# A change to a kernel

A Trainium2 kernel in Tile for eight cores. Each change is traced through the code before it is run; then its result is given, and at the end why.

## The inputs

From the reference program:

~~~python
D_MODEL = 1024
BATCH = 1
SEQ = 4096
DEPTH = 1
CHUNK = 64
N_MIXERS = 2
N_POOL_LAYERS = (DEPTH + N_MIXERS - 1) // N_MIXERS
N_GLA_LAYERS = DEPTH // N_MIXERS
POOL_WIDTH = D_MODEL
POOL_WINDOWS = (2, 4, 8, 16)
POOL_GROUPS = len(POOL_WINDOWS)
POOL_GROUP_DIM = POOL_WIDTH // POOL_GROUPS
GLA_HEADS = 4
GLA_KEY_WIDTH = D_MODEL // 2
GLA_VALUE_WIDTH = D_MODEL
GLA_HEAD_K = GLA_KEY_WIDTH // GLA_HEADS
GLA_HEAD_V = GLA_VALUE_WIDTH // GLA_HEADS
GLA_GATE_RANK = 16
GLA_GATE_NORMALIZER = 16.0
GLA_IN_WIDTH = 2 * GLA_KEY_WIDTH + 2 * GLA_VALUE_WIDTH + GLA_GATE_RANK
RMS_EPS = 1e-6
kernel_name = "hybrid_pool_gla_streaming_trunk"
_drawn_inputs = setup_float32
def setup_float32(seed: int = 0) -> dict:
    key = jax.random.key(0)
    ks = jax.random.split(key, 16)
    nrm = jax.random.normal
    f32 = jnp.float32
    NP, NG = N_POOL_LAYERS, N_GLA_LAYERS
    return {
        "x": nrm(ks[0], (BATCH, SEQ, D_MODEL), f32),
        "norm_w": 1.0 + 0.02 * nrm(ks[1], (DEPTH, D_MODEL), f32),
        "pool_in_w": nrm(ks[2], (NP, D_MODEL, 2 * POOL_WIDTH), f32) * D_MODEL ** -0.5,
        "pool_group_w": nrm(ks[3], (NP, POOL_GROUPS, POOL_GROUP_DIM, POOL_GROUP_DIM), f32) * POOL_GROUP_DIM ** -0.5,
        "pool_group_b": 0.02 * nrm(ks[4], (NP, POOL_GROUPS, POOL_GROUP_DIM), f32),
        "pool_scale": 1.0 + 0.1 * nrm(ks[5], (NP, POOL_WIDTH), f32),
        "pool_out_w": nrm(ks[6], (NP, POOL_WIDTH, D_MODEL), f32) * POOL_WIDTH ** -0.5,
        "gla_in_w": nrm(ks[7], (NG, D_MODEL, GLA_IN_WIDTH), f32) * D_MODEL ** -0.5,
        "gla_gk_w": nrm(ks[8], (NG, GLA_GATE_RANK, GLA_KEY_WIDTH), f32) * GLA_GATE_RANK ** -0.5,
        "gla_gk_b": 0.02 * nrm(ks[9], (NG, GLA_KEY_WIDTH), f32),
        "gla_head_norm_w": 1.0 + 0.02 * nrm(ks[10], (NG, GLA_HEAD_V), f32),
        "gla_out_w": nrm(ks[11], (NG, GLA_VALUE_WIDTH, D_MODEL), f32) * GLA_VALUE_WIDTH ** -0.5,
        "final_norm_w": 1.0 + 0.02 * nrm(ks[12], (D_MODEL,), f32),
    }
def setup_float32(seed=0):
    import zlib
    import numpy as np
    out = dict(_drawn_inputs(seed))
    spreads = {}
    factors = {'norm_w': 3.958, 'pool_group_b': 5.392, 'final_norm_w': 2.888}
    for name, (base, spread) in spreads.items():
        noise = np.random.default_rng([zlib.crc32(name.encode()), seed]).standard_normal(out[name].shape)
        drawn = base * np.exp(spread * noise) if base else spread * noise
        out[name] = __import__('jax').numpy.asarray(drawn.astype(out[name].dtype))
    for name, factor in factors.items():
        out[name] = (out[name] * factor).astype(out[name].dtype)
    return out
def setup_inputs():
    return {k: jnp.asarray(v).astype(jnp.bfloat16) for k, v in setup_float32(0).items()}
~~~

## The kernel

This version passes the check below.

~~~python
import numpy as np
import concourse.bass as bass
from concourse import masks, mybir
from concourse.libnrt import ArmIdentity
from concourse.replica_groups import get_dma_mask_from_physical
F32 = mybir.dt.float32
BF16 = mybir.dt.bfloat16
ACT = mybir.ActivationFunctionType
ALU = mybir.AluOpType
ENG = mybir.EngineType
WINDOWS = (2, 4, 8, 16)
EPS = 1e-6
HALO = 16
ROWS = 512
D = 1024
N_ARM = 128
LINKS = (0, 3, 1, 2)
ORDER = (6, 7, 4, 5, 2, 3, 0, 1)
def input_shard_spec():
    return {"x": (None, ("core_a", "core_b", "hbm"), None)}
def core_table():
    t = np.zeros((8, 1 + 4 * 16), np.float32)
    for c in range(8):
        t[c, 0] = 0.0 if c == 0 else 1.0
        for g, w in enumerate(WINDOWS):
            for s in range(16):
                t[c, 1 + g * 16 + s] = w / min(s + 1, w) if c == 0 else 1.0
    return t
def mask_between(src, dst):
    return get_dma_mask_from_physical(src.rid * 8 + src.pnc, dst.rid * 8 + dst.pnc)
def kernel(tc, ins, outs):
    nc = tc.nc
    xr = ins["x"].rearrange("b (t p) d -> (b t) p d", p=128)
    dst = outs[0].rearrange("b (r t p) d -> t p (b r) d", t=4, p=128)
    in_rows = ins["pool_in_w"].rearrange("n d c -> (n d) c")
    in_w = ins["pool_in_w"].rearrange("n (k p) c -> p (n k) c", p=128)
    out_w = ins["pool_out_w"].rearrange("n (k p) c -> p (n k) c", p=128)
    g_w = ins["pool_group_w"].rearrange("n g (k p) c -> p (n g) k c", p=128)
    table = nc.inline_tensor(core_table(), name="core_table")
    where = {a.logical: a.pa for a in (ArmIdentity(k, n=N_ARM) for k in range(N_ARM))}
    with (
        tc.tile_pool(name="const", bufs=1) as cp,
        tc.tile_pool(name="work", bufs=2) as wp,
        tc.tile_pool(name="small", bufs=6) as sp,
        tc.psum_pool(name="ptr", bufs=2) as ptr,
        tc.psum_pool(name="pmm", bufs=6) as pmm,
        tc.manual_schedule(engines={ENG.PE, ENG.Activation, ENG.DVE, ENG.Pool, ENG.SP}),
    ):
        recv = cp.tile([128, 4, 7, D], BF16, name="recv")
        wf = cp.tile([128, 8, D], BF16, name="wf")
        hal = nc.dram_tensor("halos", [HALO, 8, D], BF16)[:]
        xs = [cp.tile([128, D], BF16, name=f"x{t}") for t in range(4)]
        xh = cp.tile([HALO, D], BF16, name="xh")
        idb = cp.tile([128, 128], BF16, name="idb")
        zero = cp.tile([128, 512], BF16, name="zero")
        wg = cp.tile([128, 8, D], BF16, name="wg")
        wo = cp.tile([128, 8, D], BF16, name="wo")
        ws = cp.tile([128, D], BF16, name="ws")
        mine = cp.tile([128, D], BF16, name="mine")
        gw = cp.tile([128, 4, 2, 256], BF16, name="gw")
        vecs = cp.tile([24, 128], BF16, name="vecs")
        vec = cp.tile([128, 24], F32, name="vec")
        nw, gb, sc = vec[:, 0:8], vec[:, 8:16], vec[:, 16:24]
        tab = cp.tile([128, 65], F32, name="tab")
        fw = cp.tile([128, D], BF16, name="fw")
        mhalf = cp.tile([128, 1], F32, name="mhalf")
        hT = cp.tile([128, 8, HALO + ROWS], BF16, name="hT")
        sg = cp.tile([128, 8, ROWS], BF16, name="sg")
        v = cp.tile([128, 8, HALO + ROWS], BF16, name="v")
        init = cp.tile([128, 8], F32, name="init")
        os_ = [cp.tile([128, D], BF16, name=f"o{t}") for t in range(4)]
        with tc.collective(
            replica_groups=[list(range(8))], shared_outs=[recv[:], wf[:], hal], sems=9
        ) as cc:
            nc.vector.memset(zero[:], 0.0)
            for t in range(2):
                nc.sync.dma_start(out=xs[t][:], in_=xr[t])
            nc.scalar.dma_start(out=vecs[0:8, :], in_=ins["norm_w"].rearrange("n (k p) -> (n k) p", p=128))
            nc.scalar.dma_start(out=vecs[8:16, :], in_=ins["pool_group_b"].rearrange("n g (k p) -> (n g k) p", p=128))
            nc.scalar.dma_start(out=vecs[16:24, :], in_=ins["pool_scale"].rearrange("n (k p) -> (n k) p", p=128))
            pid = nc.sync.partition_id()
            nc.sync.dma_start(out=ws[:], in_=in_rows[bass.ds(pid * 128, 128), 0:D])
            nc.sync.dma_start(out=gw[:], in_=g_w)
            nc.sync.dma_start(out=wg[:, :, 0:256], in_=in_w[:, :, D : D + 256])
            nc.sync.dma_start(out=xs[2][:], in_=xr[2])
            nc.sync.dma_start(out=wg[:, :, 256:512], in_=in_w[:, :, D + 256 : D + 512])
            nc.sync.dma_start(out=xs[3][:], in_=xr[3])
            for a in (512, 768):
                nc.sync.dma_start(out=wg[:, :, a : a + 256], in_=in_w[:, :, D + a : D + a + 256])
            nc.sync.dma_start(out=tab[:], in_=table[bass.ds(pid, 1), :].to_broadcast([128, 65]))
            masks.make_identity(nc, idb[:])
            nc.gpsimd.memset(mhalf[:], -0.5)
            warm = sp.tile([128, 1], BF16, name="warm")
            nc.scalar.activation(warm[:], zero[:, 0:1], ACT.Silu)
            pw = pmm.tile([128, 512], F32, name="pm")
            for _ in range(9):
                nc.tensor.matmul(pw[:], zero[:, 0:128], zero[:], start=True, stop=True)
            pv = ptr.tile([128, 8, 128], BF16, name="pt")
            nc.tensor.transpose(pv[:, 0, 0:24], vecs[:], idb[:24, :24])
            def stats(src, n, split):
                ss = sp.tile([128, 2], F32, name="ss")
                ms = sp.tile([128, 1], F32, name="ms")
                junk = wp.tile([128, D], BF16, name="junk")
                if split:
                    junk2 = wp.tile([128, 512], BF16, name="junk2")
                    nc.scalar.activation(
                        junk[:n, 0:512], src[:n, 0:512], ACT.Square, scale=1.0 / 32.0, accum_out=ss[:n, 0:1]
                    )
                    nc.vector.scalar_tensor_tensor(
                        junk2[:n],
                        src[:n, 512:],
                        1.0 / 1024.0,
                        src[:n, 512:],
                        ALU.mult,
                        ALU.mult,
                        accum_out=ss[:n, 1:2],
                    )
                    nc.vector.scalar_tensor_tensor(ms[:n], ss[:n, 0:1], EPS, ss[:n, 1:2], ALU.add, ALU.add)
                else:
                    nc.scalar.activation(junk[:n], src[:n], ACT.Square, scale=1.0 / 32.0, accum_out=ss[:n, 0:1])
                    nc.vector.tensor_scalar(ms[:n], ss[:n, 0:1], EPS, None, ALU.add)
                rs = sp.tile([128, 1], F32, name="rs")
                nc.gpsimd.tensor_tensor(rs[:n], ms[:n], mhalf[:n], ALU.pow)
                return rs
            def normalize(src, rs, n, mask):
                xn = wp.tile([128, D], BF16, name="xn")
                if mask is None:
                    nc.vector.tensor_scalar(xn[:n], src[:n], rs[:n], None, ALU.mult)
                else:
                    nc.vector.tensor_scalar(xn[:n], src[:n], rs[:n], mask[:n], ALU.mult, ALU.mult)
                pt = ptr.tile([128, 8, 128], BF16, name="pt")
                for k in range(8):
                    nc.tensor.transpose(pt[:, k, :n], xn[:n, k * 128 : (k + 1) * 128], idb[:n, :n])
                return pt
            def evacuate(pt, n, col):
                nc.vector.tensor_tensor(
                    hT[:, 0:4, col : col + n],
                    pt[:, 0:4, :n],
                    nw[:, 0:4].unsqueeze(2).to_broadcast([128, 4, n]),
                    ALU.mult,
                )
                for k in range(4, 8):
                    nc.scalar.activation(hT[:, k, col : col + n], pt[:, k, :n], ACT.Copy, scale=nw[:, k : k + 1])
            def gate(m, c0, n):
                pg = pmm.tile([128, 512], F32, name="pm")
                for k in range(8):
                    nc.tensor.matmul(
                        pg[:, :n],
                        wg[:, k, m * 128 : (m + 1) * 128],
                        hT[:, k, HALO + c0 : HALO + c0 + n],
                        start=k == 0,
                        stop=k == 7,
                    )
                nc.scalar.activation(sg[:, m, c0 : c0 + n], pg[:, :n], ACT.Silu)
            def scale_gate(m, c0, n):
                cols = slice(c0, c0 + n)
                nc.vector.tensor_scalar(sg[:, m, cols], sg[:, m, cols], sc[:, m : m + 1], None, ALU.mult)
            def fold_transpose():
                pt = ptr.tile([128, 8, 128], BF16, name="pt")
                for k in range(8):
                    nc.tensor.transpose(pt[:, k, :], ws[:, k * 128 : (k + 1) * 128], idb[:])
                wsT = wp.tile([128, 8, 128], BF16, name="wsT", bufs=1)
                nc.vector.tensor_copy(wsT[:, 0:4], pt[:, 0:4])
                nc.scalar.activation(wsT[:, 4:8], pt[:, 4:8], ACT.Copy)
                return wsT
            def fold_multiply(wsT):
                for h in range(2):
                    pf = pmm.tile([128, 512], F32, name="pm")
                    for gg in range(2):
                        g = 2 * h + gg
                        for k in range(2):
                            nc.tensor.matmul(
                                pf[:, gg * 256 : (gg + 1) * 256],
                                wsT[:, 2 * g + k, :],
                                gw[:, g, k, :],
                                start=k == 0,
                                stop=k == 1,
                            )
                    for gg in range(2):
                        g = 2 * h + gg
                        cols, src = slice(g * 256, (g + 1) * 256), pf[:, gg * 256 : (gg + 1) * 256]
                        if gg == 0:
                            nc.scalar.activation(mine[:, cols], src, ACT.Copy, scale=1.0 / WINDOWS[g])
                        else:
                            nc.vector.tensor_scalar(mine[:, cols], src, 1.0 / WINDOWS[g], None, ALU.mult)
                inc = cc.remote_dma_broadcast_einops(wf[:], mine[:], remote_sem=cc.sems[7], repeat="R p f -> S p R f")
                cc.wait_inc(cc.sems[7], inc, acquire=[wf[:]])
            def halo_exchange():
                inc = cc.remote_dma_broadcast_einops(
                    hal, xs[3][128 - HALO :, :], remote_sem=cc.sems[8], repeat="R p f -> S p R f"
                )
                cc.wait_inc(cc.sems[8], inc, acquire=[hal])
                nc.sync.dma_start(out=xh[:].unsqueeze(1), in_=hal[:, bass.ds((pid + 7) % 8, 1), :])
            sums, ys, zs = [], [], []
            def values(t, part, between=None):
                s0, s1 = t * 128, (t + 1) * 128
                e0, e1 = (0 if t == 0 else HALO + s0), HALO + s1
                if part == 0:
                    sums.append(wp.tile([128, 8, 128], F32, name="su"))
                    ys.append(wp.tile([128, 8, 128], BF16, name="y"))
                    zs.append(wp.tile([128, 8, 128], BF16, name="z"))
                su, y, z = sums[t], ys[t], zs[t]
                for i in range(4 * part, 4 * part + 4):
                    m = ORDER[i]
                    g, w = m // 2, WINDOWS[m // 2]
                    pv = pmm.tile([128, 512], F32, name="pm")
                    for k in range(8):
                        nc.tensor.matmul(
                            pv[:, : e1 - e0],
                            wf[:, k, m * 128 : (m + 1) * 128],
                            hT[:, k, e0:e1],
                            start=k == 0,
                            stop=k == 7,
                        )
                    nc.scalar.activation(v[:, m, e0:e1], pv[:, : e1 - e0], ACT.Copy)
                    here = v[:, m, HALO + s0 : HALO + s1]
                    if t == 0:
                        nc.vector.tensor_reduce(
                            init[:, m : m + 1], v[:, m, HALO - w : HALO], mybir.AxisListType.X, ALU.add
                        )
                        first = init[:, m : m + 1]
                    elif t == 1:
                        nc.vector.tensor_tensor(
                            init[:, m : m + 1], sums[0][:, m, 127:128], gb[:, m : m + 1], ALU.add
                        ) if g else None
                        first = init[:, m : m + 1]
                    else:
                        first = sums[t - 1][:, m, 127:128]
                    if g or t == 0:
                        nc.vector.tensor_tensor_scan(
                            su[:, m, :],
                            here,
                            v[:, m, HALO + s0 - w : HALO + s1 - w],
                            first,
                            ALU.add,
                            ALU.subtract,
                        )
                    else:
                        nc.vector.scalar_tensor_tensor(
                            z[:, m, :],
                            v[:, m, HALO + s0 - 1 : HALO + s1 - 1],
                            gb[:, m : m + 1],
                            here,
                            ALU.add,
                            ALU.subtract,
                        )
                    if i % 2 == 1:
                        ms = slice(m - 1, m + 1)
                        if t == 0:
                            nc.vector.tensor_tensor(
                                su[:, ms, 0:16],
                                su[:, ms, 0:16],
                                tab[:, 1 + g * 16 : 17 + g * 16].unsqueeze(1).to_broadcast([128, 2, 16]),
                                ALU.mult,
                            )
                        if g or t == 0:
                            nc.vector.scalar_tensor_tensor(
                                z[:, ms, :],
                                v[:, ms, HALO + s0 : HALO + s1],
                                -float(w),
                                su[:, ms, :],
                                ALU.mult,
                                ALU.add,
                            )
                        if t == 0:
                            for mm in (m - 1, m):
                                nc.vector.scalar_tensor_tensor(
                                    y[:, mm, :], z[:, mm, :], gb[:, mm : mm + 1], sg[:, mm, s0:s1], ALU.add, ALU.mult
                                )
                        else:
                            nc.vector.tensor_tensor(y[:, ms, :], z[:, ms, :], sg[:, ms, s0:s1], ALU.mult)
                    if between is not None and i % 4 == 1:
                        between()
            state = {}
            def project(t):
                h = wp.tile([128, D], F32, name="h")
                junk = wp.tile([128, D], BF16, name="junk")
                ss = sp.tile([128, 2], F32, name="ss")
                po = [pmm.tile([128, 512], F32, name="pm") for _ in range(2)]
                qs = [slice(0, 512), slice(512, 1024)]
                for part in range(2):
                    for q in range(2):
                        for i in range(6) if part == 0 else range(6, 8):
                            k = ORDER[i]
                            nc.tensor.matmul(po[q][:], ys[t][:, k, :], wo[:, k, qs[q]], start=i == 0, stop=i == 7)
                for q in range(2):
                    nc.vector.tensor_tensor(h[:, qs[q]], po[q][:], xs[t][:, qs[q]], ALU.add)
                    nc.scalar.activation(
                        junk[:, qs[q]], h[:, qs[q]], ACT.Square, scale=1.0 / 32.0, accum_out=ss[:, q : q + 1]
                    )
                state[t] = (h, ss)
            def finish(t):
                h, ss = state[t]
                o = os_[t]
                ms = sp.tile([128, 1], F32, name="ms")
                nc.vector.scalar_tensor_tensor(ms[:], ss[:, 0:1], EPS, ss[:, 1:2], ALU.add, ALU.add)
                rs = sp.tile([128, 1], F32, name="rs")
                nc.gpsimd.tensor_tensor(rs[:], ms[:], mhalf[:], ALU.pow)
                if t < 3:
                    hs = wp.tile([128, D], BF16, name="xn")
                    nc.scalar.activation(hs[:], h[:], ACT.Copy, scale=rs[:])
                    nc.gpsimd.tensor_tensor(o[:], hs[:], fw[:], ALU.mult)
                else:
                    for q in range(2):
                        qs = slice(q * 512, (q + 1) * 512)
                        nc.vector.scalar_tensor_tensor(o[:, qs], h[:, qs], rs[:], fw[:, qs], ALU.mult, ALU.mult)
                deliver(t)
            def deliver(t):
                o = os_[t]
                for arm in tc.SwitchCoreId([ENG.Pool, ENG.SP], n=N_ARM):
                    r = arm.logical % 8
                    root = arm.logical - r
                    pa = where[root]
                    spread = {j: mask_between(where[root + j], pa) for j in range(8)}
                    group = {j: LINKS.index((where[root + j].pnc // 2) ^ (pa.pnc // 2)) if t == 3 else 0 for j in range(8)}
                    sem = {j: cc.sems[t + group[j]] for j in range(8)}
                    if r == 0:
                        if t == 0:
                            cc.wait_entry_barrier(synchronizes=[])
                        nc.sync.dma_start(out=dst[t, :, 0, :], in_=o[:])
                        for gr in range(4 if t == 3 else 1):
                            ranks = [j for j in range(1, 8) if group[j] == gr]
                            total = sum(bin(spread[j]).count("1") for j in ranks)
                            cc.wait_inc(cc.sems[t + gr], total, acquire=[recv[:, t, j - 1] for j in ranks])
                            if t < 3:
                                nc.sync.dma_start(out=dst[t, :, 1:8, :], in_=recv[:, t])
                            else:
                                for j in ranks:
                                    nc.sync.dma_start(out=dst[t, :, j, :], in_=recv[:, t, j - 1])
                    else:
                        cc.remote_dma(
                            recv[:, t, r - 1, :],
                            o[:],
                            remote_sem=sem[r],
                            pid=pa.pnc,
                            routing_id=pa.rid,
                            dma_engine_mask=spread[r],
                        )
            rs0 = stats(xs[0], 128, True)
            rs1 = stats(xs[1], 128, True)
            nc.vector.tensor_copy(vec[:], pv[:, 0, 0:24])
            wsT = fold_transpose()
            pt0 = normalize(xs[0], rs0, 128, None)
            evacuate(pt0, 128, HALO)
            pt1 = normalize(xs[1], rs1, 128, None)
            evacuate(pt1, 128, HALO + 128)
            fold_multiply(wsT)
            rs2 = stats(xs[2], 128, True)
            for c0 in (0, 128):
                for m in range(2):
                    gate(m, c0, 128)
            pt2 = normalize(xs[2], rs2, 128, None)
            evacuate(pt2, 128, HALO + 256)
            halo_exchange()
            rs3 = stats(xs[3], 128, False)
            for q in range(2):
                nc.gpsimd.dma_start(out=wo[:, :, q * 512 : (q + 1) * 512], in_=out_w[:, :, q * 512 : (q + 1) * 512])
            nc.gpsimd.dma_start(out=fw[:], in_=ins["final_norm_w"][:].unsqueeze(0).to_broadcast([128, D]))
            for m in range(2):
                gate(m, 256, 128)
                scale_gate(m, 0, 384)
            for m in (2, 3):
                gate(m, 0, 384)
            pt3 = normalize(xs[3], rs3, 128, None)
            evacuate(pt3, 128, HALO + 384)
            for m in (4, 5):
                gate(m, 0, 384)
                scale_gate(m - 2, 0, 384)
            rsh = stats(xh, HALO, False)
            pth = normalize(xh, rsh, HALO, tab[:, 0:1])
            evacuate(pth, HALO, 0)
            for m in (6, 7):
                gate(m, 0, 384)
                scale_gate(m - 2, 0, 384)
            for m in (6, 7):
                scale_gate(m, 0, 384)
            values(0, 0)
            values(0, 1)
            for t in range(2):
                values(t + 1, 0, None if t == 0 else (lambda: finish(0)))
                project(t)
                values(t + 1, 1)
            for m in range(4):
                gate(m, 384, 128)
                scale_gate(m, 384, 128)
            finish(1)
            project(2)
            for m in range(4, 8):
                gate(m, 384, 128)
                scale_gate(m, 384, 128)
            finish(2)
            values(3, 0)
            values(3, 1)
            project(3)
            finish(3)
~~~

## The check

Each version is built for the chip and then run in the instruction-level simulator with its race detector on. The run must end, and the outputs must be finite and agree with the reference within bounds. A version can fail by a data race, a semaphore race, a deadlock, NaN or inf, wrong values, a read of memory that it has not written, or a refusal by the build. The simulator fills memory that was never written with NaN and refuses most reads of bytes that still belong to an earlier tile. Tile gives a tile its slot at its first write; tiles of one tag take their slots in the order in which the code first writes them, while other ready work may be reordered; a deadlock over slots is found when the kernel is built. The race detector takes semaphore waits and drains, with what follows from them, as order. Queue order serves between TensorE's matmuls and transposes, except in the row-tile case below; on another engine it does not order a compute instruction's write after an earlier compute instruction's read, whatever the distance. It also counts as data races, when nothing orders them, two engines on one PSUM bank and 32-partition quadrant, reads included; two matmuls from different row tiles of one tiling mode into one bank and quadrant; and two Pool instructions in which different Q7 cores both read or both write the same 16 partitions, the cores being counted from each operand's start partition. A wait on an engine's compute instruction covers its earlier compute instructions. Most reads of SBUF or PSUM bytes last written under another tensor's name are refused, padding included.

## Change 1, to the kernel above

~~~diff
--- before.py
+++ after.py
@@ -19,12 +19,14 @@
 def input_shard_spec():
     return {"x": (None, ("core_a", "core_b", "hbm"), None)}
 def core_table():
-    t = np.zeros((8, 1 + 4 * 16), np.float32)
+    t = np.zeros((8, 130), np.float32)
     for c in range(8):
         t[c, 0] = 0.0 if c == 0 else 1.0
         for g, w in enumerate(WINDOWS):
             for s in range(16):
                 t[c, 1 + g * 16 + s] = w / min(s + 1, w) if c == 0 else 1.0
+    t[:, 65:129] = 1.0 - t[:, 1:65]
+    t[:, 129] = t[:, 1] - 1.0
     return t
 def mask_between(src, dst):
     return get_dma_mask_from_physical(src.rid * 8 + src.pnc, dst.rid * 8 + dst.pnc)
@@ -61,35 +63,42 @@
         vecs = cp.tile([24, 128], BF16, name="vecs")
         vec = cp.tile([128, 24], F32, name="vec")
         nw, gb, sc = vec[:, 0:8], vec[:, 8:16], vec[:, 16:24]
-        tab = cp.tile([128, 65], F32, name="tab")
+        tab = cp.tile([128, 130], F32, name="tab")
+        btab = cp.tile([128, 6, 16], F32, name="btab")
+        srow = cp.tile([1, D], BF16, name="srow")
+        gbs = cp.tile([128, 8], F32, name="gbs")
         fw = cp.tile([128, D], BF16, name="fw")
         mhalf = cp.tile([128, 1], F32, name="mhalf")
         hT = cp.tile([128, 8, HALO + ROWS], BF16, name="hT")
         sg = cp.tile([128, 8, ROWS], BF16, name="sg")
-        v = cp.tile([128, 8, HALO + ROWS], BF16, name="v")
-        init = cp.tile([128, 8], F32, name="init")
+        v = cp.tile([128, 8, 2 * HALO + ROWS], BF16, name="v")
         os_ = [cp.tile([128, D], BF16, name=f"o{t}") for t in range(4)]
         with tc.collective(
             replica_groups=[list(range(8))], shared_outs=[recv[:], wf[:], hal], sems=9
         ) as cc:
             nc.vector.memset(zero[:], 0.0)
-            for t in range(2):
-                nc.sync.dma_start(out=xs[t][:], in_=xr[t])
+            nc.sync.dma_start(out=xs[0][:], in_=xr[0])
+            nc.scalar.dma_start(out=srow[:], in_=ins["pool_scale"][:])
+            nc.sync.dma_start(out=xs[1][:], in_=xr[1])
             nc.scalar.dma_start(out=vecs[0:8, :], in_=ins["norm_w"].rearrange("n (k p) -> (n k) p", p=128))
             nc.scalar.dma_start(out=vecs[8:16, :], in_=ins["pool_group_b"].rearrange("n g (k p) -> (n g k) p", p=128))
             nc.scalar.dma_start(out=vecs[16:24, :], in_=ins["pool_scale"].rearrange("n (k p) -> (n k) p", p=128))
+            nc.scalar.dma_start(out=xs[3][128 - HALO :, :], in_=xr[3, 128 - HALO :, :])
             pid = nc.sync.partition_id()
             nc.sync.dma_start(out=ws[:], in_=in_rows[bass.ds(pid * 128, 128), 0:D])
             nc.sync.dma_start(out=gw[:], in_=g_w)
             nc.sync.dma_start(out=wg[:, :, 0:256], in_=in_w[:, :, D : D + 256])
             nc.sync.dma_start(out=xs[2][:], in_=xr[2])
             nc.sync.dma_start(out=wg[:, :, 256:512], in_=in_w[:, :, D + 256 : D + 512])
-            nc.sync.dma_start(out=xs[3][:], in_=xr[3])
+            nc.sync.dma_start(out=xs[3][: 128 - HALO, :], in_=xr[3, : 128 - HALO, :])
             for a in (512, 768):
                 nc.sync.dma_start(out=wg[:, :, a : a + 256], in_=in_w[:, :, D + a : D + a + 256])
-            nc.sync.dma_start(out=tab[:], in_=table[bass.ds(pid, 1), :].to_broadcast([128, 65]))
+            nc.sync.dma_start(out=tab[:], in_=table[bass.ds(pid, 1), :].to_broadcast([128, 130]))
             masks.make_identity(nc, idb[:])
             nc.gpsimd.memset(mhalf[:], -0.5)
+            ones = sp.tile([1, 128], BF16, name="ones")
+            nc.vector.memset(ones[:], 1.0)
+            nc.vector.memset(v[:, :, 0:HALO], 0.0)
             warm = sp.tile([128, 1], BF16, name="warm")
             nc.scalar.activation(warm[:], zero[:, 0:1], ACT.Silu)
             pw = pmm.tile([128, 512], F32, name="pm")
@@ -97,6 +106,17 @@
                 nc.tensor.matmul(pw[:], zero[:, 0:128], zero[:], start=True, stop=True)
             pv = ptr.tile([128, 8, 128], BF16, name="pt")
             nc.tensor.transpose(pv[:, 0, 0:24], vecs[:], idb[:24, :24])
+            scb = wp.tile([128, D], F32, name="h")
+            for q in range(2):
+                pb = pmm.tile([128, 512], F32, name="pm")
+                nc.tensor.matmul(pb[:], ones[:], srow[:, q * 512 : (q + 1) * 512], start=True, stop=True)
+                for g in (2 * q, 2 * q + 1):
+                    nc.scalar.activation(
+                        scb[:, g * 256 : (g + 1) * 256],
+                        pb[:, (g - 2 * q) * 256 : (g - 2 * q + 1) * 256],
+                        ACT.Copy,
+                        scale=1.0 / WINDOWS[g],
+                    )
             def stats(src, n, split):
                 ss = sp.tile([128, 2], F32, name="ss")
                 ms = sp.tile([128, 1], F32, name="ms")
@@ -152,9 +172,6 @@
                         stop=k == 7,
                     )
                 nc.scalar.activation(sg[:, m, c0 : c0 + n], pg[:, :n], ACT.Silu)
-            def scale_gate(m, c0, n):
-                cols = slice(c0, c0 + n)
-                nc.vector.tensor_scalar(sg[:, m, cols], sg[:, m, cols], sc[:, m : m + 1], None, ALU.mult)
             def fold_transpose():
                 pt = ptr.tile([128, 8, 128], BF16, name="pt")
                 for k in range(8):
@@ -176,13 +193,8 @@
                                 start=k == 0,
                                 stop=k == 1,
                             )
-                    for gg in range(2):
-                        g = 2 * h + gg
-                        cols, src = slice(g * 256, (g + 1) * 256), pf[:, gg * 256 : (gg + 1) * 256]
-                        if gg == 0:
-                            nc.scalar.activation(mine[:, cols], src, ACT.Copy, scale=1.0 / WINDOWS[g])
-                        else:
-                            nc.vector.tensor_scalar(mine[:, cols], src, 1.0 / WINDOWS[g], None, ALU.mult)
+                    cols = slice(h * 512, (h + 1) * 512)
+                    nc.vector.tensor_tensor(mine[:, cols], pf[:], scb[:, cols], ALU.mult)
                 inc = cc.remote_dma_broadcast_einops(wf[:], mine[:], remote_sem=cc.sems[7], repeat="R p f -> S p R f")
                 cc.wait_inc(cc.sems[7], inc, acquire=[wf[:]])
             def halo_exchange():
@@ -191,120 +203,135 @@
                 )
                 cc.wait_inc(cc.sems[8], inc, acquire=[hal])
                 nc.sync.dma_start(out=xh[:].unsqueeze(1), in_=hal[:, bass.ds((pid + 7) % 8, 1), :])
-            sums, ys, zs = [], [], []
-            def values(t, part, between=None):
+            def load_rest():
+                for a in (4, 0):
+                    nc.sync.dma_start(out=wo[:, a : a + 4, :], in_=out_w[:, a : a + 4, :])
+                nc.sync.dma_start(out=fw[:], in_=ins["final_norm_w"][:].unsqueeze(0).to_broadcast([128, D]))
+            sums, ys, zs, waiting, late = [], [], [], [], []
+            def flush():
+                while waiting:
+                    waiting.pop(0)()
+            def values(t, part, after=None):
                 s0, s1 = t * 128, (t + 1) * 128
                 e0, e1 = (0 if t == 0 else HALO + s0), HALO + s1
+                b0 = 2 * HALO + s0
+                c0, c1 = HALO + e0, 2 * HALO + s1
                 if part == 0:
-                    sums.append(wp.tile([128, 8, 128], F32, name="su"))
+                    sums.append(wp.tile([128, 8, HALO + 128], F32, name="su"))
                     ys.append(wp.tile([128, 8, 128], BF16, name="y"))
                     zs.append(wp.tile([128, 8, 128], BF16, name="z"))
                 su, y, z = sums[t], ys[t], zs[t]
-                for i in range(4 * part, 4 * part + 4):
-                    m = ORDER[i]
-                    g, w = m // 2, WINDOWS[m // 2]
-                    pv = pmm.tile([128, 512], F32, name="pm")
-                    for k in range(8):
-                        nc.tensor.matmul(
-                            pv[:, : e1 - e0],
-                            wf[:, k, m * 128 : (m + 1) * 128],
-                            hT[:, k, e0:e1],
-                            start=k == 0,
-                            stop=k == 7,
-                        )
-                    nc.scalar.activation(v[:, m, e0:e1], pv[:, : e1 - e0], ACT.Copy)
-                    here = v[:, m, HALO + s0 : HALO + s1]
-                    if t == 0:
-                        nc.vector.tensor_reduce(
-                            init[:, m : m + 1], v[:, m, HALO - w : HALO], mybir.AxisListType.X, ALU.add
-                        )
-                        first = init[:, m : m + 1]
-                    elif t == 1:
-                        nc.vector.tensor_tensor(
-                            init[:, m : m + 1], sums[0][:, m, 127:128], gb[:, m : m + 1], ALU.add
-                        ) if g else None
-                        first = init[:, m : m + 1]
-                    else:
-                        first = sums[t - 1][:, m, 127:128]
-                    if g or t == 0:
-                        nc.vector.tensor_tensor_scan(
-                            su[:, m, :],
-                            here,
-                            v[:, m, HALO + s0 - w : HALO + s1 - w],
-                            first,
-                            ALU.add,
-                            ALU.subtract,
-                        )
-                    else:
-                        nc.vector.scalar_tensor_tensor(
-                            z[:, m, :],
-                            v[:, m, HALO + s0 - 1 : HALO + s1 - 1],
-                            gb[:, m : m + 1],
-                            here,
-                            ALU.add,
-                            ALU.subtract,
-                        )
-                    if i % 2 == 1:
-                        ms = slice(m - 1, m + 1)
-                        if t == 0:
-                            nc.vector.tensor_tensor(
-                                su[:, ms, 0:16],
-                                su[:, ms, 0:16],
-                                tab[:, 1 + g * 16 : 17 + g * 16].unsqueeze(1).to_broadcast([128, 2, 16]),
-                                ALU.mult,
-                            )
-                        if g or t == 0:
+                for p in range(2 * part, 2 * part + 2):
+                    pair = ORDER[2 * p : 2 * p + 2]
+                    g, w = pair[0] // 2, WINDOWS[pair[0] // 2]
+                    ms = slice(pair[0], pair[1] + 1)
+                    for m in pair:
+                        pv = pmm.tile([128, 512], F32, name="pm")
+                        for k in range(8):
+                            nc.tensor.matmul(
+                                pv[:, : e1 - e0],
+                                wf[:, k, m * 128 : (m + 1) * 128],
+                                hT[:, k, e0:e1],
+                                start=k == 0,
+                                stop=k == 7,
+                            )
+                        nc.scalar.activation(v[:, m, c0:c1], pv[:, : e1 - e0], ACT.Copy)
+                        if g:
+                            nc.vector.tensor_tensor_scan(
+                                su[:, m, HALO - (c1 - c0 - 128) :],
+                                v[:, m, c0:c1],
+                                v[:, m, c0 - w : c1 - w],
+                                gbs[:, m : m + 1] if t == 0 else sums[t - 1][:, m, HALO + 127 : HALO + 128],
+                                ALU.add,
+                                ALU.subtract,
+                            )
+                        else:
                             nc.vector.scalar_tensor_tensor(
-                                z[:, ms, :],
-                                v[:, ms, HALO + s0 : HALO + s1],
-                                -float(w),
-                                su[:, ms, :],
-                                ALU.mult,
+                                z[:, m, :],
+                                v[:, m, b0 - 1 : c1 - 1],
+                                gbs[:, m : m + 1],
+                                v[:, m, b0:c1],
                                 ALU.add,
-                            )
-                        if t == 0:
-                            for mm in (m - 1, m):
-                                nc.vector.scalar_tensor_tensor(
-                                    y[:, mm, :], z[:, mm, :], gb[:, mm : mm + 1], sg[:, mm, s0:s1], ALU.add, ALU.mult
-                                )
-                        else:
-                            nc.vector.tensor_tensor(y[:, ms, :], z[:, ms, :], sg[:, ms, s0:s1], ALU.mult)
-                    if between is not None and i % 4 == 1:
-                        between()
+                                ALU.subtract,
+                            )
+                        if waiting:
+                            waiting.pop(0)()
+                    def mix(g=g, w=w, ms=ms):
+                        if t == 0 and g:
+                            first = su[:, ms, HALO : 2 * HALO]
+                            fix = tab[:, 1 + g * 16 : 17 + g * 16].unsqueeze(1).to_broadcast([128, 2, 16])
+                            nc.vector.tensor_tensor(first, first, fix, ALU.mult)
+                            nc.vector.tensor_tensor(first, first, btab[:, ms.start - 2 : ms.stop - 2], ALU.add)
+                        elif t == 0:
+                            nc.vector.scalar_tensor_tensor(
+                                z[:, ms, 0:1], v[:, ms, b0 : b0 + 1], tab[:, 129:130], z[:, ms, 0:1], ALU.mult, ALU.add
+                            )
+                        if g:
+                            nc.vector.scalar_tensor_tensor(
+                                z[:, ms, :], v[:, ms, b0:c1], -float(w), su[:, ms, HALO:], ALU.mult, ALU.add
+                            )
+                    def product(ms=ms):
+                        nc.vector.tensor_tensor(y[:, ms, :], z[:, ms, :], sg[:, ms, s0:s1], ALU.mult)
+                    waiting.append(mix)
+                    (waiting if t < 3 else late).append(product)
+                    if after is not None:
+                        after[p - 2 * part]()
             state = {}
             def project(t):
-                h = wp.tile([128, D], F32, name="h")
-                junk = wp.tile([128, D], BF16, name="junk")
-                ss = sp.tile([128, 2], F32, name="ss")
                 po = [pmm.tile([128, 512], F32, name="pm") for _ in range(2)]
                 qs = [slice(0, 512), slice(512, 1024)]
+                last = t == 3
+                if last:
+                    for q in range(2):
+                        nc.tensor.matmul(po[q][:], idb[:], xs[t][:, qs[q]], start=True, stop=False)
                 for part in range(2):
                     for q in range(2):
                         for i in range(6) if part == 0 else range(6, 8):
                             k = ORDER[i]
-                            nc.tensor.matmul(po[q][:], ys[t][:, k, :], wo[:, k, qs[q]], start=i == 0, stop=i == 7)
+                            nc.tensor.matmul(
+                                po[q][:], ys[t][:, k, :], wo[:, k, qs[q]], start=i == 0 and not last, stop=i == 7
+                            )
+                if last:
+                    state[t] = po
+                    return
+                h = wp.tile([128, D], F32, name="h")
                 for q in range(2):
                     nc.vector.tensor_tensor(h[:, qs[q]], po[q][:], xs[t][:, qs[q]], ALU.add)
+                state[t] = h
+            def rstd(t):
+                h = state[t]
+                junk = wp.tile([128, D], BF16, name="junk")
+                ss = sp.tile([128, 1], F32, name="s1")
+                ms = sp.tile([128, 1], F32, name="ms")
+                rs = sp.tile([128, 1], F32, name="rs")
+                nc.scalar.activation(junk[:], h[:], ACT.Square, scale=1.0 / 32.0, accum_out=ss[:])
+                nc.gpsimd.tensor_scalar(ms[:], ss[:], EPS, None, ALU.add)
+                nc.gpsimd.tensor_tensor(rs[:], ms[:], mhalf[:], ALU.pow)
+                state[t] = (h, rs)
+            def finish(t):
+                h, rs = state[t]
+                hs = wp.tile([128, D], BF16, name="xn")
+                nc.scalar.activation(hs[:], h[:], ACT.Copy, scale=rs[:])
+                nc.gpsimd.tensor_tensor(os_[t][:], hs[:], fw[:], ALU.mult)
+                deliver(t)
+            def finish_last():
+                po, o = state[3], os_[3]
+                hf = wp.tile([128, D], F32, name="h")
+                junk = wp.tile([128, D], BF16, name="junk")
+                ss = sp.tile([128, 2], F32, name="ss")
+                ms = sp.tile([128, 1], F32, name="ms")
+                rs = sp.tile([128, 1], F32, name="rs")
+                for q in range(2):
+                    qs = slice(q * 512, (q + 1) * 512)
                     nc.scalar.activation(
-                        junk[:, qs[q]], h[:, qs[q]], ACT.Square, scale=1.0 / 32.0, accum_out=ss[:, q : q + 1]
+                        junk[:, qs], po[q][:], ACT.Square, scale=1.0 / 32.0, accum_out=ss[:, q : q + 1]
                     )
-                state[t] = (h, ss)
-            def finish(t):
-                h, ss = state[t]
-                o = os_[t]
-                ms = sp.tile([128, 1], F32, name="ms")
                 nc.vector.scalar_tensor_tensor(ms[:], ss[:, 0:1], EPS, ss[:, 1:2], ALU.add, ALU.add)
-                rs = sp.tile([128, 1], F32, name="rs")
                 nc.gpsimd.tensor_tensor(rs[:], ms[:], mhalf[:], ALU.pow)
-                if t < 3:
-                    hs = wp.tile([128, D], BF16, name="xn")
-                    nc.scalar.activation(hs[:], h[:], ACT.Copy, scale=rs[:])
-                    nc.gpsimd.tensor_tensor(o[:], hs[:], fw[:], ALU.mult)
-                else:
-                    for q in range(2):
-                        qs = slice(q * 512, (q + 1) * 512)
-                        nc.vector.scalar_tensor_tensor(o[:, qs], h[:, qs], rs[:], fw[:, qs], ALU.mult, ALU.mult)
-                deliver(t)
+                nc.vector.tensor_tensor(hf[:, 512:], po[1][:], fw[:, 512:], ALU.mult)
+                nc.scalar.activation(o[:, 512:], hf[:, 512:], ACT.Copy, scale=rs[:])
+                nc.vector.scalar_tensor_tensor(o[:, 0:512], po[0][:], rs[:], fw[:, 0:512], ALU.mult, ALU.mult)
+                deliver(3)
             def deliver(t):
                 o = os_[t]
                 for arm in tc.SwitchCoreId([ENG.Pool, ENG.SP], n=N_ARM):
@@ -344,52 +371,43 @@
             evacuate(pt0, 128, HALO)
             pt1 = normalize(xs[1], rs1, 128, None)
             evacuate(pt1, 128, HALO + 128)
+            halo_exchange()
             fold_multiply(wsT)
+            load_rest()
             rs2 = stats(xs[2], 128, True)
             for c0 in (0, 128):
                 for m in range(2):
                     gate(m, c0, 128)
             pt2 = normalize(xs[2], rs2, 128, None)
             evacuate(pt2, 128, HALO + 256)
-            halo_exchange()
             rs3 = stats(xs[3], 128, False)
-            for q in range(2):
-                nc.gpsimd.dma_start(out=wo[:, :, q * 512 : (q + 1) * 512], in_=out_w[:, :, q * 512 : (q + 1) * 512])
-            nc.gpsimd.dma_start(out=fw[:], in_=ins["final_norm_w"][:].unsqueeze(0).to_broadcast([128, D]))
             for m in range(2):
                 gate(m, 256, 128)
-                scale_gate(m, 0, 384)
             for m in (2, 3):
                 gate(m, 0, 384)
             pt3 = normalize(xs[3], rs3, 128, None)
             evacuate(pt3, 128, HALO + 384)
-            for m in (4, 5):
-                gate(m, 0, 384)
-                scale_gate(m - 2, 0, 384)
+            nc.vector.tensor_tensor(gbs[:], gb, sc, ALU.mult)
+            for m in range(2, 8):
+                nc.vector.tensor_scalar(
+                    btab[:, m - 2], tab[:, 65 + m // 2 * 16 : 81 + m // 2 * 16], gbs[:, m : m + 1], None, ALU.mult
+                )
+            gate(4, 0, 384)
             rsh = stats(xh, HALO, False)
             pth = normalize(xh, rsh, HALO, tab[:, 0:1])
             evacuate(pth, HALO, 0)
-            for m in (6, 7):
+            for m in (5, 6, 7):
                 gate(m, 0, 384)
-                scale_gate(m - 2, 0, 384)
-            for m in (6, 7):
-                scale_gate(m, 0, 384)
             values(0, 0)
             values(0, 1)
-            for t in range(2):
-                values(t + 1, 0, None if t == 0 else (lambda: finish(0)))
+            for t in range(3):
+                values(t + 1, 0)
                 project(t)
-                values(t + 1, 1)
-            for m in range(4):
-                gate(m, 384, 128)
-                scale_gate(m, 384, 128)
-            finish(1)
-            project(2)
-            for m in range(4, 8):
-                gate(m, 384, 128)
-                scale_gate(m, 384, 128)
-            finish(2)
-            values(3, 0)
-            values(3, 1)
+                values(t + 1, 1, [lambda: rstd(t), lambda: finish(t)])
+            flush()
+            for p in range(4):
+                for m in ORDER[2 * p : 2 * p + 2]:
+                    gate(m, 384, 128)
+                late[p]()
             project(3)
-            finish(3)
+            finish_last()
~~~

### Trace

1. The hunks in order.
 - `core_table` becomes 8×130: columns 65–128 hold 1−f, column 129 holds f[0]−1.
 - `tab` widens to 130. `btab`, `srow` and `gbs` are new, `init` goes, and `v` grows to 544 columns.
 - Loads: `srow` and the last 16 rows of `xs[3]` go on the Activation queue. `ones` and `v[:, :, 0:16]` are memset.
 - `scb` (tag "h") is built through two "pm" banks.
 - `scale_gate` is deleted; `fold_multiply` multiplies by `scb`.
 - `load_rest` moves `wo` and `fw` to SP.
 - `values` is rewritten with deferred `mix`/`product`, and `su` is 144 wide.
 - `project`, `rstd`, `finish` and `finish_last` are split; tile 3 adds the residual on TensorE.
 - Main order: `halo_exchange` comes before `fold_multiply`; `gbs`/`btab` are computed; a new loop closes the kernel.

2. Table. For core 0, g=0, s=0: f = 2/1 = 2, so column 129 is 1; other cores have f=1, giving 0. `t[:, 65:129] = 1.0 - t[:, 1:65]` is 64 on 64. The broadcast DMA was widened to `[128, 130]`. Closed.

3. Does moving `pool_scale` keep the algebra? Before, y = (z+gb)·sg·sc. Now `mine` carries sc/w per output column, so z carries sc; the bias is `gbs` = gb·sc; sg is unscaled. (z·sc + gb·sc)·sg is the same. Pooling is linear per channel, so the scale passes through it.

4. `scb`: `ones` [1,128] against `srow` [1,512] gives 128×512 F32, one bank each. For q=1, g=3 the source is `pb[:, 256:512]`, the destination 768:1024. Both 512-column halves are written before `fold_multiply` reads them. The multiply has one PSUM input, `pf`, and one SBUF input, which the Trainium skill's PSUM page allows VectorE; output is SBUF bf16. K=1 and K=24 both start at row 0, so no second row tile appears.

5. Scan at t=0: e0=0, e1=144, c0=16, c1=160. The output `su[:, m, 16 - 16 :]` is 144 wide; inputs are `v[16:160]` and `v[16-w:160-w]`. For w=16 the latter starts at column 0. Are columns 0–15 written? `nc.vector.memset(v[:, :, 0:HALO], 0.0)` does that under the name `v`. At halo position 15 the sum covers the last w values plus `gbs`, so output column 16 onward is window sum plus bias.
 At t=1: c0=160, c1=288, output `su[16:]` is 128 wide, the seed `sums[0][:, m, 143]`. At t=3: c0=416, c1=544, exactly the width of `v`.

6. Core-0 correction. In `mix`, (S+gbs)·f + gbs·(1−f) = S·f + gbs. `btab` row m−2 uses `65 + m // 2 * 16`, and the slice for pair (6,7) is rows 4:6, for (2,3) rows 0:2: six rows, all written. The fix touches su 16–31, never the seed column 143. For g=0, z[0] = 0 + gbs − v0, then +v0·1 = gbs; the old value was 2·v0−2·v0+gb. Equal. For g=0 `su` is unwritten, but no branch reads it.

7. Are all products emitted before `project` reads `ys`? After the first pair `waiting` holds mix0, product0; the next pair pops both. After `values(0, 1)` it holds mix and product of pair 3; `values(1, 0)` pops them in its first pair, and `project(0)` follows. The middle trip is the same. In `values(3, 0)` the first pair pops tile 2's last two; tile 3 products go to `late`. `values(3, 1)` and `flush()` leave no mix. Each `late[p]` follows the two gates writing its `sg[384:512]`, and `project(3)` comes after four of them. The lambdas over `t` run inside the same trip, and `mix` binds g, w, ms by default arguments.

8. Slots, two per tag. "h" order: scb, h0, h1, h2, hf. h1 needs scb free (last read in `fold_multiply`); h2 needs `finish(0)`, issued in `values(1, 1)` before `project(2)`; hf needs `finish(1)`. su2 first writes in `values(2, 0)`, after tile 1's last scan reads su0. z2 and y2 follow product(0,3) and `project(0)`; z3 and y3 follow the corresponding tile-1 uses. "pm" has six: the last po pair is first written after every gate, whose activation frees the bank. No cycle over slots.

9. Engine order. Does DVE ever sit ahead of something it must feed? `h` adds in `project(0)` wait for PE, PE for products already earlier on DVE, those for scans whose PE matmuls precede. ACT's square in `rstd(0)` comes after the h adds; Pool's pow after that; ACT's `hs` a pair later. No loop.

10. Collectives swapped: every core sends the halo, waits sems[8], then sends `mine`, waits sems[7]. For its data the halo send needs only the Activation DMA of rows 112–127. `mine` needs the SP loads of `ws` and `gw`, queued before the halo wait, and `srow` from the Activation queue; in DVE's order it also follows `normalize`, whose pow results are issued on Pool before that wait. If the wait blocks Pool or SP, nothing required for any core's halo send lies behind it. Semaphores stay distinct (7, 8), one increment source each. Entry-barrier internals are left out; no printed line ties the barrier to the old order.

11. Loads. `xs[3]` rows 0–111 and 112–127 are disjoint and cover the tile before `stats`. `wo` is loaded in k halves 4:8 and 0:4, covering all eight; `fw` is broadcast before Pool uses it. Neither casts, which the Trainium skill's DMA page makes the condition for a load on SP.

12. `project(3)`: identity matmul `start=True`, later ones `start=i == 0 and not last` = False, so ys sums add to x in separate banks. `finish_last`: ACT squares both banks; DVE's `ms` needs both columns of `ss`, so the following DVE reads of po[1] and po[0] come after the ACT reads. ACT's later output reads `hf`, in SBUF, not the bank. Only `hf[:, 512:]` is written and read. No bank conflict. Pool's new `tensor_scalar` uses SBUF only, at partition 0, each core on its own partitions.

13. Space, bytes per partition: constants 165132 (recv 57344, three weights 49152, hT 8448, v 8704, sg 8192, xs and os_ 16384, others 16908). Work is 2×17920+2048 = 37888. Sum 203020. Small pool: `ones` 6×256 = 1536, five narrow tags about 960 at 32 bytes each, total about 205516 against about 208 KiB. It fits by about 7 KiB, even with narrow tags at 128 bytes (about 208396) by about 4 KiB.

14. Weighing: the riskiest new read is the scan over `v[:, m, c0 - w : c1 - w]` at w=16, closed by the memset of columns 0–15; next is the swapped exchange, closed by step 10. No fault was found; the remainder is the unseen collective internals and rounding, where the bias joins the scan in F32. A pass is forecast.

Verdict before the run: it passes the check (chance of passing: 85 in 100).

### Result

The version passed the check.

## Why change 1 passed

A near version read memory that it had not written, or went out of bounds:

~~~text
concourse.bass_interp.WorkerFailure: Worker process crashed during simulation: 1 (exit code 1), 2 (exit code 1), 3 (exit code 1), 4 (exit code 1), 5 (exit code 1), 6 (exit code 1), 7 (exit code 1), 8 (exit code 1)
Worker 1 raised RuntimeError: Attempt to read data for sbuf tensor sg_134 (id: 29) accessed memory that's uninitialized
(The other workers' errors are in this exception's `raised`, and on stderr.)
~~~

From that version to this one:

~~~diff
--- before.py
+++ after.py
@@ -208,5 +208,5 @@
                     nc.sync.dma_start(out=wo[:, a : a + 4, :], in_=out_w[:, a : a + 4, :])
                 nc.sync.dma_start(out=fw[:], in_=ins["final_norm_w"][:].unsqueeze(0).to_broadcast([128, D]))
-            sums, ys, zs, waiting = [], [], [], []
+            sums, ys, zs, waiting, late = [], [], [], [], []
             def flush():
                 while waiting:
@@ -273,5 +273,6 @@
                     def product(ms=ms):
                         nc.vector.tensor_tensor(y[:, ms, :], z[:, ms, :], sg[:, ms, s0:s1], ALU.mult)
-                    waiting.extend([mix, product])
+                    waiting.append(mix)
+                    (waiting if t < 3 else late).append(product)
                     if after is not None:
                         after[p - 2 * part]()
@@ -404,7 +405,9 @@
                 project(t)
                 values(t + 1, 1, [lambda: rstd(t), lambda: finish(t)])
-            for m in ORDER:
-                gate(m, 384, 128)
             flush()
+            for p in range(4):
+                for m in ORDER[2 * p : 2 * p + 2]:
+                    gate(m, 384, 128)
+                late[p]()
             project(3)
             finish_last()
~~~

The easiest place to break was tile 3's use of `sg`. Columns 384–511 of `sg` are written only by `gate(m, 384, 128)`; the earlier gates stop at 384. The change moves those gates behind `values(3, 1)`, so every tile-3 product must be emitted after them.

The passing version does this: `(waiting if t < 3 else late).append(product)` keeps the four products out of the queue that the value loop pops. The closing loop then calls `late[p]()` after the two gates of that pair, and `project(3)` follows all four.

In the near version `waiting.extend([mix, product])` let the second pair of `values(3, 0)` pop the first pair's product, which reads `sg[:, 6:8, 384:512]`. The products of the next two pairs are popped the same way in `values(3, 1)`. Only the fourth pair's waits until `flush()`, after the gates. The message names `sg` as uninitialized. Only `product` reads `sg`, and the columns of tiles 0 to 2 were already written, so the reader is a tile-3 product, and the first popped one comes first in the code.

The deciding rule is in the code and the check: a read that stands before its only writer in program order has no producer to wait for, and the simulator refuses most reads of bytes never written. Scans and corrections also hold: `nc.vector.memset(v[:, :, 0:HALO], 0.0)` covers the reach of w=16.

The trace in hindsight. The forecast was right. Step 7 decided it: tile-3 products go to `late`, and each `late[p]` follows the two gates writing `sg[384:512]`. The near run confirms that this ordering was the live risk, though step 14 ranked the scan and the swapped exchange above it.

Step 10 is false in "one increment source each": in each push broadcast all eight cores add to every receiver's semaphore. Its "If the wait blocks Pool or SP" was a guess; by default `cc.wait_inc` executes nothing and holds no engine itself. Later accesses of the acquired buffers wait for the count, here on SP the `xh` load, which reads `hal`. The entry barrier was left out there. Step 13's sums recount exactly: 165132, 37888, 203020, 205516 and 208396. The pass settles the space doubt at the build and the exchange doubt in the simulator; no chip run is shown.

To carry over. When work is put into a deferred queue and its producer is moved later, trace which call pops each item and check that the producing write to the same columns has already been emitted.
